# A change to a kernel

A Trainium2 kernel in Tile. Each change is traced through the code before it is run; then its result is given, and at the end why.

## The inputs

From the reference program:

~~~python
D_MODEL = 1024
BATCH = 1
SEQ = 512
DEPTH = 2
CHUNK = 64
Q_BLOCK = 128
N_MIXERS = 2
ATTN_HEADS = 8
ATTN_HEAD_DIM = 64
ATTN_WIDTH = ATTN_HEADS * 2 * ATTN_HEAD_DIM
ROPE_DIM = ATTN_HEAD_DIM // 4
ROPE_THETA = 500000.0
CONV_WIDTH = 3
CONV_CH = D_MODEL
D_FF = -(-8 * D_MODEL // (3 * 256)) * 256
ALPHA = (2 * DEPTH) ** 0.25
BETA = (8 * DEPTH) ** -0.25
N_ATTN_LAYERS = (DEPTH + 1) // 2
N_CONV_LAYERS = DEPTH // 2
LN_EPS = 1e-5
NEG_INF = -1e30
kernel_name = "hybrid_diffattn_shortconv_deepnorm"
_drawn_inputs = setup_inputs
def setup_inputs(seed: int = 0) -> dict:
    key = jax.random.key(seed)
    ks = jax.random.split(key, 18)
    f32 = jnp.float32
    def nrm(k, shape, scale):
        return jax.random.normal(k, shape, f32) * scale
    NA, NC, Dh = N_ATTN_LAYERS, N_CONV_LAYERS, ATTN_HEAD_DIM
    return {
        'x': nrm(ks[0], (BATCH, SEQ, D_MODEL), 1.0),
        'attn_w_qkv': nrm(ks[1], (NA, D_MODEL, 3 * ATTN_WIDTH), D_MODEL ** -0.5),
        'attn_w_o': nrm(ks[2], (NA, ATTN_WIDTH, D_MODEL), ATTN_WIDTH ** -0.5 * BETA),
        'attn_lambda_q1': nrm(ks[3], (NA, Dh), 0.1),
        'attn_lambda_k1': nrm(ks[4], (NA, Dh), 0.1),
        'attn_lambda_q2': nrm(ks[5], (NA, Dh), 0.1),
        'attn_lambda_k2': nrm(ks[6], (NA, Dh), 0.1),
        'attn_subln_g': 1.0 + nrm(ks[7], (NA, 2 * Dh), 0.02),
        'conv_w_in': nrm(ks[8], (NC, D_MODEL, 3 * CONV_CH), D_MODEL ** -0.5),
        'conv_w': nrm(ks[9], (NC, CONV_WIDTH, CONV_CH), CONV_WIDTH ** -0.5),
        'conv_w_out': nrm(ks[10], (NC, CONV_CH, D_MODEL), CONV_CH ** -0.5 * BETA),
        'ffn_w_gate': nrm(ks[11], (DEPTH, D_MODEL, D_FF), D_MODEL ** -0.5),
        'ffn_w_up': nrm(ks[12], (DEPTH, D_MODEL, D_FF), D_MODEL ** -0.5),
        'ffn_w_down': nrm(ks[13], (DEPTH, D_FF, D_MODEL), D_FF ** -0.5 * BETA),
        'ln1_g': 1.0 + nrm(ks[14], (DEPTH, D_MODEL), 0.02),
        'ln1_b': nrm(ks[15], (DEPTH, D_MODEL), 0.02),
        'ln2_g': 1.0 + nrm(ks[16], (DEPTH, D_MODEL), 0.02),
        'ln2_b': nrm(ks[17], (DEPTH, D_MODEL), 0.02),
    }
def setup_inputs(seed=0):
    import zlib
    import numpy as np
    out = dict(_drawn_inputs(seed))
    spreads = {}
    factors = {'attn_lambda_q1': 6.489,
     'attn_lambda_k1': 4.713,
     'attn_lambda_q2': 8.0,
     'attn_subln_g': 8.0}
    for name, (base, spread) in spreads.items():
        noise = np.random.default_rng([zlib.crc32(name.encode()), seed]).standard_normal(out[name].shape)
        drawn = base * np.exp(spread * noise) if base else spread * noise
        out[name] = __import__('jax').numpy.asarray(drawn.astype(out[name].dtype))
    for name, factor in factors.items():
        out[name] = (out[name] * factor).astype(out[name].dtype)
    return out
~~~

## The kernel

This version passes the check below.

~~~python
import math
from contextlib import ExitStack
import numpy as np
import concourse.bass as bass
import concourse.tile as tile
from concourse import mybir
from concourse._compat import with_exitstack
from concourse.masks import make_identity
F32 = mybir.dt.float32
F32R = mybir.dt.float32r
AF = mybir.ActivationFunctionType
ALU = mybir.AluOpType
AX = mybir.AxisListType
P = 128
S = 512
D = 1024
H = 8
DH = 64
DFF = 2816
NT = S // P
KD = D // P
KF = DFF // P
ALPHA = 4.0 ** 0.25
EPS = 1e-5
LAM0 = 0.8 - 0.6 * math.exp(-0.3 * 0)
NEG = -1e30
DOWN_GROUPS = (2, 4, 4, 4, 4, 4)
PROJ_GROUPS = (4, 4)
@with_exitstack
def trunk(ctx: ExitStack, tc: tile.TileContext, t: dict):
    nc = tc.nc
    const = ctx.enter_context(tc.tile_pool(name="const", bufs=1))
    act = ctx.enter_context(tc.tile_pool(name="act", bufs=1))
    wpool = ctx.enter_context(tc.tile_pool(name="wpool", bufs=2))
    work = ctx.enter_context(tc.tile_pool(name="work", bufs=2))
    small = ctx.enter_context(tc.tile_pool(name="small", bufs=6))
    psum = ctx.enter_context(tc.tile_pool(name="psum", bufs=8, space=bass.MemoryType.PSUM))
    def bank(name):
        return psum.tile([P, 512], F32, tag="ps", name=name)
    def split(hi, lo, src, scale=None):
        if scale is None:
            nc.scalar.copy(hi, src)
            nc.vector.tensor_tensor(lo, src, hi.bitcast(F32), op=ALU.subtract)
        else:
            nc.scalar.activation(hi, src, AF.Copy, scale=scale)
            nc.vector.scalar_tensor_tensor(
                lo, src, scale, hi.bitcast(F32), op0=ALU.mult, op1=ALU.subtract
            )
    def weights(src, k, n, name):
        raw = wpool.tile([P, k, n], F32, tag="raw", name=f"raw_{name}")
        nc.sync.dma_start(raw, src)
        hi = wpool.tile([P, k, n], F32R, tag="whi", name=f"whi_{name}")
        lo = wpool.tile([P, k, n], F32R, tag="wlo", name=f"wlo_{name}")
        split(hi, lo, raw)
        return hi, lo
    def mm3(out, lhs, rhs, first, last):
        (lh, ll), (rh, rl) = lhs, rhs
        nc.tensor.matmul(out, lh, rh, start=first, stop=False)
        nc.tensor.matmul(out, lh, rl, start=False, stop=False)
        nc.tensor.matmul(out, ll, rh, start=False, stop=last)
    ident = const.tile([P, P], F32, name="ident")
    make_identity(nc, ident)
    mhalf = const.tile([P, 4], F32, name="mhalf")
    nc.gpsimd.memset(mhalf, -0.5)
    def rsqrt(out, in_):
        nc.gpsimd.tensor_tensor(out, in_, mhalf[:, : out.shape[-1]], op=ALU.pow)
    res = act.tile([P, NT, D], F32, name="res")
    def new_xT(name):
        hi = act.tile([P, KD, S], F32R, tag="xT_hi", name=f"{name}_hi")
        lo = act.tile([P, KD, S], F32R, tag="xT_lo", name=f"{name}_lo")
        return hi, lo
    def load_norm(g, b, name):
        gt = work.tile([P, D], F32, tag="ln_g", name=f"g_{name}", bufs=1)
        bt = work.tile([P, D], F32, tag="ln_b", name=f"b_{name}", bufs=1)
        nc.sync.dma_start(gt, g.partition_broadcast(P))
        nc.sync.dma_start(bt, b.partition_broadcast(P))
        return gt, bt
    def norm_tile(tt, stats, gb, xT, out, name):
        g, b = gb
        r = res[:, tt, :]
        mv = small.tile([P, 2], F32, tag="mv", name=f"mv_{name}_{tt}")
        nc.vector.bn_aggr(mv, stats)
        ve = small.tile([P, 1], F32, tag="ve", name=f"ve_{name}_{tt}")
        nc.vector.tensor_scalar_add(ve, mv[:, 1:2], EPS)
        rstd = small.tile([P, 1], F32, tag="rstd", name=f"rstd_{name}_{tt}")
        rsqrt(rstd, ve)
        nc.vector.scalar_tensor_tensor(r, r, mv[:, 0:1], g, op0=ALU.subtract, op1=ALU.mult)
        for hf in range(2):
            sl = slice(hf * 512, (hf + 1) * 512)
            nc.vector.scalar_tensor_tensor(
                r[:, sl], r[:, sl], rstd, b[:, sl], op0=ALU.mult, op1=ALU.add
            )
            if out is not None:
                nc.sync.dma_start(out[tt * P : (tt + 1) * P, sl], r[:, sl])
                continue
            tp = bank(f"tp_{name}_{tt}_{hf}")
            for j in range(4):
                nc.tensor.transpose(
                    tp[:, j * P : (j + 1) * P], r[:, hf * 512 + j * P : hf * 512 + (j + 1) * P], ident
                )
            ks = slice(hf * 4, hf * 4 + 4)
            ts = slice(tt * P, (tt + 1) * P)
            split(xT[0][:, ks, ts], xT[1][:, ks, ts], tp.rearrange("p (k q) -> p k q", k=4))
    def project_norm(lhs, w, groups, gb, xT, out, name):
        offs = [sum(groups[:i]) for i in range(len(groups))]
        kt_all = sum(groups)
        tail = len(groups) - 2
        stats = [
            small.tile([P, 2, 6], F32, tag="stats", name=f"st_{name}_{tt}") for tt in range(NT)
        ]
        def lhs_of(k, tt):
            ts = slice(tt * P, (tt + 1) * P)
            return lhs[0][:, k, ts], lhs[1][:, k, ts]
        for hf in range(2):
            sl = slice(hf * 512, (hf + 1) * 512)
            ps = [bank(f"o_{name}_{hf}_{tt}") for tt in range(NT)]
            wt = []
            for gi, n in enumerate(groups):
                wg = weights(w[:, hf, offs[gi] : offs[gi] + n, :], n, 512, f"{name}_{hf}_{gi}")
                wt.append(wg)
                if hf == 1 and gi >= tail:
                    continue
                for j in range(n):
                    k = offs[gi] + j
                    for tt in range(NT):
                        mm3(ps[tt], lhs_of(k, tt), (wg[0][:, j, :], wg[1][:, j, :]),
                            k == 0, k == kt_all - 1)
            for tt in range(NT):
                if hf == 1:
                    for gi in range(tail, len(groups)):
                        for j in range(groups[gi]):
                            k = offs[gi] + j
                            mm3(ps[tt], lhs_of(k, tt), (wt[gi][0][:, j, :], wt[gi][1][:, j, :]),
                                k == 0, k == kt_all - 1)
                r = res[:, tt, sl]
                nc.vector.scalar_tensor_tensor(r, r, ALPHA, ps[tt], op0=ALU.mult, op1=ALU.add)
                nc.vector.bn_stats(stats[tt][:, hf, :], r)
                if hf == 1:
                    norm_tile(tt, stats[tt], gb, xT, out, name)
    xT = new_xT("x0")
    with ExitStack() as actx:
        attn = actx.enter_context(tc.tile_pool(name="attn", bufs=1))
        ahead = actx.enter_context(tc.tile_pool(name="ahead", bufs=2))
        v_sb = attn.tile([P, NT, D], F32, name="v_sb")
        oT = (
            attn.tile([P, H, S], F32R, name="oT_hi"),
            attn.tile([P, H, S], F32R, name="oT_lo"),
        )
        tabs = attn.tile([P, 4, S], F32, name="tabs")
        lam4 = attn.tile([P, 4, DH], F32, name="lam4")
        gsub = attn.tile([P, 1], F32, name="gsub")
        for k in range(KD):
            raw = ahead.tile([P, S], F32, tag="sw", name=f"xraw_{k}")
            nc.sync.dma_start(raw, t["xT"][:, k, :])
            split(xT[0][:, k, :], xT[1][:, k, :], raw)
        for ch in range(2):
            ps = [bank(f"v_{ch}_{tt}") for tt in range(NT)]
            for kg in range(4):
                wg = weights(t["wv"][:, ch, 2 * kg : 2 * kg + 2, :], 2, 512, f"v{ch}_{kg}")
                for j in range(2):
                    k = 2 * kg + j
                    for tt in range(NT):
                        ts = slice(tt * P, (tt + 1) * P)
                        mm3(ps[tt], (xT[0][:, k, ts], xT[1][:, k, ts]),
                            (wg[0][:, j, :], wg[1][:, j, :]), k == 0, k == KD - 1)
            for tt in range(NT):
                nc.scalar.copy(v_sb[:, tt, ch * 512 : (ch + 1) * 512], ps[tt])
        nc.sync.dma_start(tabs, t["rope"])
        nc.sync.dma_start(lam4, t["lam"].partition_broadcast(P))
        nc.sync.dma_start(gsub, t["subg"])
        nc.sync.dma_start(res, t["x"].rearrange("(t p) d -> p t d", p=P))
        nc.vector.tensor_scalar_mul(gsub, gsub, 1.0 - LAM0)
        ldot = attn.tile([P, 2], F32, name="ldot")
        lprod = attn.tile([P, 2, DH], F32, name="lprod")
        nc.vector.tensor_tensor(lprod, lam4[:, 0::2, :], lam4[:, 1::2, :], op=ALU.mult)
        nc.vector.reduce_sum(ldot, lprod, axis=AX.X)
        nc.scalar.activation(ldot, ldot, AF.Exp)
        nlam = attn.tile([P, 1], F32, name="nlam")
        nc.vector.tensor_tensor(nlam, ldot[:, 1:2], ldot[:, 0:1], op=ALU.subtract)
        nc.vector.tensor_scalar_add(nlam, nlam, -LAM0)
        swap = [i + 8 if i < 8 else i - 8 if i < 16 else i for i in range(32)]
        def project_qk(h):
            wg = weights(t["wqk"][h], KD, 256, f"qk{h}")
            out = []
            for i, nm in enumerate("qk"):
                ps = bank(f"{nm}_{h}")
                for k in range(KD):
                    cs = slice(i * P, (i + 1) * P)
                    mm3(ps, (wg[0][:, k, cs], wg[1][:, k, cs]),
                        (xT[0][:, k, :], xT[1][:, k, :]), k == 0, k == KD - 1)
                sw = ahead.tile([P, S], F32, tag="sw", name=f"sw_{nm}{h}")
                nc.vector.stream_shuffle(sw, ps, swap)
                rot = ahead.tile([P, S], F32, tag=f"rot{nm}", name=f"rot_{nm}{h}")
                nc.vector.tensor_tensor(rot, ps, tabs[:, 2 * i, :], op=ALU.mult)
                nc.gpsimd.tensor_tensor(sw, sw, tabs[:, 2 * i + 1, :], op=ALU.mult)
                nc.vector.tensor_tensor(rot, rot, sw, op=ALU.add)
                hi = ahead.tile([P, S], F32R, tag=f"hi{nm}", name=f"hi_{nm}{h}")
                lo = ahead.tile([P, S], F32R, tag=f"lo{nm}", name=f"lo_{nm}{h}")
                split(hi, lo, rot)
                out.append((rot, hi, lo))
            return out
        def scores(h, qk):
            (q, q_hi, q_lo), (k, k_hi, k_lo) = qk
            maps = []
            for qt in range(NT):
                n = (qt + 1) * P
                qs = slice(qt * P, (qt + 1) * P)
                ps = [bank(f"s_{h}_{qt}_{c}") for c in range(2)]
                rows = [slice(c * DH, (c + 1) * DH) for c in range(2)]
                if qt == 0:
                    for c in range(2):
                        nc.tensor.matmul(ps[c][:, :n], q[rows[c], qs], k[rows[c], :n], start=True, stop=True)
                else:
                    for step, (a, b) in enumerate(((q_hi, k_hi), (q_hi, k_lo), (q_lo, k_hi))):
                        for c in range(2):
                            nc.tensor.matmul(ps[c][:, :n], a[rows[c], qs], b[rows[c], :n],
                                             start=step == 0, stop=step == 2)
                pr = []
                for c in range(2):
                    nc.vector.memset(ps[c][:DH, n - DH : n], NEG)
                    nm = small.tile([P, 1], F32, tag="nm", name=f"nm_{h}_{qt}_{c}")
                    nc.vector.tensor_reduce(nm, ps[c][:, :n], axis=AX.X, op=ALU.max, negate=True)
                    pc = ahead.tile([P, S], F32, tag=f"p{c}", name=f"p_{h}_{qt}_{c}")
                    sm = small.tile([P, 1], F32, tag="sm", name=f"sm_{h}_{qt}_{c}")
                    nc.scalar.activation(pc[:, :n], ps[c][:, :n], AF.Exp, bias=nm, accum_out=sm)
                    rs = small.tile([P, 1], F32, tag=f"rs{c}", name=f"rs_{h}_{qt}_{c}")
                    nc.vector.reciprocal(rs, sm)
                    pr.append((pc, rs))
                (p0, r0), (p1, r1) = pr
                nc.vector.tensor_scalar(p1[:, :n], p1[:, :n], r1, nlam, op0=ALU.mult, op1=ALU.mult)
                am = ahead.tile([P, S], F32, tag="am", name=f"am_{h}_{qt}", bufs=4)
                nc.vector.scalar_tensor_tensor(am[:, :n], p0[:, :n], r0, p1[:, :n], op0=ALU.mult, op1=ALU.add)
                maps.append(am)
            return maps
        def values(h, maps):
            hs = slice(h * P, (h + 1) * P)
            ops = bank(f"o_{h}")
            for qt in range(NT):
                n = (qt + 1) * P
                tp = bank(f"aT_{h}_{qt}")
                for kb in range(qt + 1):
                    nc.tensor.transpose(tp[:, kb * P : (kb + 1) * P], maps[qt][:, kb * P : (kb + 1) * P], ident)
                aT = ahead.tile([P, S], F32, tag="aT", name=f"aTs_{h}_{qt}")
                if qt % 2:
                    nc.vector.tensor_copy(aT[:, :n], tp[:, :n])
                else:
                    nc.scalar.copy(aT[:, :n], tp[:, :n])
                for kb in range(qt + 1):
                    nc.tensor.matmul(ops[:, qt * P : (qt + 1) * P], aT[:, kb * P : (kb + 1) * P],
                                     v_sb[:, kb, hs], start=kb == 0, stop=kb == qt)
            sq = ahead.tile([P, S], F32, tag="sq", name=f"sq_{h}", bufs=1)
            nc.scalar.activation(sq, ops, AF.Square)
            ms = small.tile([P, NT], F32, tag="ms", name=f"ms_{h}")
            nc.vector.reduce_sum(ms, sq.rearrange("p (t e) -> p t e", t=NT), axis=AX.X)
            nc.vector.tensor_scalar(ms, ms, 1.0 / P, EPS, op0=ALU.mult, op1=ALU.add)
            rr = small.tile([P, NT], F32, tag="rr", name=f"rr_{h}")
            rsqrt(rr, ms)
            on = ahead.tile([P, NT, P], F32, tag="on", name=f"on_{h}", bufs=1)
            nc.vector.tensor_tensor(on, ops.rearrange("p (t e) -> p t e", t=NT),
                                    rr.unsqueeze(2).broadcast_to([P, NT, P]), op=ALU.mult)
            tp = bank(f"oT_{h}")
            for qt in range(NT):
                nc.tensor.transpose(tp[:, qt * P : (qt + 1) * P], on[:, qt, :], ident)
            split(oT[0][:, h, :], oT[1][:, h, :], tp, scale=gsub)
        qk = {}
        maps = {}
        for h in range(H + 2):
            if h < H:
                qk[h] = project_qk(h)
            if 0 <= h - 1 < H:
                maps[h - 1] = scores(h - 1, qk.pop(h - 1))
            if 0 <= h - 2 < H:
                values(h - 2, maps.pop(h - 2))
        gb = load_norm(t["ln1_g"][0:1, :], t["ln1_b"][0:1, :], "a0")
        xT1 = new_xT("x1")
        project_norm(oT, t["wo"], PROJ_GROUPS, gb, xT1, None, "wo")
    def swiglu(i, xT, xT_next, out):
        with ExitStack() as fctx:
            ffn = fctx.enter_context(tc.tile_pool(name=f"ffn{i}", bufs=1))
            fwork = fctx.enter_context(tc.tile_pool(name=f"fwork{i}", bufs=2))
            hT = (
                ffn.tile([P, KF, S], F32R, name=f"hT_hi{i}"),
                ffn.tile([P, KF, S], F32R, name=f"hT_lo{i}"),
            )
            def part(ps, wg, ts):
                for j in range(2):
                    cs = slice(j * P, (j + 1) * P)
                    for k in range(KD):
                        mm3(ps[j][:, ts], (wg[0][:, k, cs], wg[1][:, k, cs]),
                            (xT[0][:, k, ts], xT[1][:, k, ts]), k == 0, k == KD - 1)
            def finish(ft, ps):
                sg = fwork.tile([P, S], F32, tag="sg", name=f"sg{i}_{ft}")
                nc.scalar.activation(sg, ps[0], AF.Silu)
                nc.vector.tensor_tensor(sg, sg, ps[1], op=ALU.mult)
                split(hT[0][:, ft, :], hT[1][:, ft, :], sg)
            lead = 2
            wgs, pss = [], []
            for ft in range(lead):
                wgs.append(weights(t["wgu"][i, ft], KD, 256, f"gu{i}_{ft}"))
                pss.append([bank(f"gu{i}_{ft}_{j}") for j in range(2)])
                part(pss[ft], wgs[ft], slice(0, 256))
            for ft in range(lead):
                part(pss[ft], wgs[ft], slice(256, 512))
                finish(ft, pss[ft])
            for ft in range(lead, KF):
                wg = weights(t["wgu"][i, ft], KD, 256, f"gu{i}_{ft}")
                ps = [bank(f"gu{i}_{ft}_{j}") for j in range(2)]
                part(ps, wg, slice(0, S))
                finish(ft, ps)
            gb = load_norm(t["ln2_g"][i : i + 1, :], t["ln2_b"][i : i + 1, :], f"f{i}")
            project_norm(hT, t["wdn"][i], DOWN_GROUPS, gb, xT_next, out, f"dn{i}")
    xT2 = new_xT("x2")
    swiglu(0, xT1, xT2, None)
    with ExitStack() as cctx:
        cv = cctx.enter_context(tc.tile_pool(name="cv", bufs=1))
        cwork = cctx.enter_context(tc.tile_pool(name="cwork", bufs=2))
        zT = (
            cv.tile([P, KD, S], F32R, name="zT_hi"),
            cv.tile([P, KD, S], F32R, name="zT_lo"),
        )
        wc = cv.tile([P, KD, 3], F32, name="wc")
        nc.sync.dma_start(wc, t["wconv"])
        def cweights(ct):
            return [weights(t["win"][ct][:, 4 * g : 4 * g + 4, :], 4, 384, f"in{ct}_{g}") for g in range(2)]
        def cpart(ps, wgs, ts):
            for k in range(KD):
                wg, j = wgs[k // 4], k % 4
                for i in range(3):
                    cs = slice(i * P, (i + 1) * P)
                    mm3(ps[i][:, ts], (wg[0][:, j, cs], wg[1][:, j, cs]),
                        (xT2[0][:, k, ts], xT2[1][:, k, ts]), k == 0, k == KD - 1)
        def cfinish(ct, ps):
            cg = cwork.tile([P, S], F32, tag="cg", name=f"cg_{ct}")
            nc.scalar.copy(cg, ps[1])
            u = cwork.tile([P, S + 2], F32, tag="u", name=f"u_{ct}")
            nc.gpsimd.memset(u[:, 0:2], 0.0)
            nc.vector.tensor_tensor(u[:, 2:], cg, ps[2], op=ALU.mult)
            y = cwork.tile([P, S], F32, tag="y", name=f"y_{ct}")
            nc.scalar.activation(y, u[:, 0:S], AF.Copy, scale=wc[:, ct, 0:1])
            for j in (1, 2):
                nc.vector.scalar_tensor_tensor(y, u[:, j : j + S], wc[:, ct, j : j + 1], y,
                                               op0=ALU.mult, op1=ALU.add)
            nc.vector.tensor_tensor(y, y, ps[0], op=ALU.mult)
            split(zT[0][:, ct, :], zT[1][:, ct, :], y)
        w0 = cweights(0)
        ps0 = [bank(f"in0_{i}") for i in range(3)]
        cpart(ps0, w0, slice(0, 256))
        cpart(ps0, w0, slice(256, 512))
        cfinish(0, ps0)
        for ct in range(1, KD):
            w = cweights(ct)
            ps = [bank(f"in{ct}_{i}") for i in range(3)]
            cpart(ps, w, slice(0, S))
            cfinish(ct, ps)
        gb = load_norm(t["ln1_g"][1:2, :], t["ln1_b"][1:2, :], "c1")
        xT3 = new_xT("x3")
        project_norm(zT, t["wco"], PROJ_GROUPS, gb, xT3, None, "wco")
    swiglu(1, xT3, None, t["out"])
def _rope():
    pos = np.arange(S, dtype=np.float32)
    inv = np.float32(500000.0) ** (-np.arange(0, 16, 2, dtype=np.float32) / np.float32(16))
    ang = (pos[:, None] * inv[None, :].astype(np.float32)).astype(np.float32)
    cos, sin = np.cos(ang).T, np.sin(ang).T
    c = np.ones((64, S), np.float32)
    s = np.zeros((64, S), np.float32)
    c[:8], c[8:16] = cos, cos
    s[:8], s[8:16] = -sin, sin
    c, s = np.concatenate([c, c]), np.concatenate([s, s])
    k = np.float32(DH ** -0.5)
    return np.ascontiguousarray(np.stack([c * k, s * k, c, s], axis=1).astype(np.float32))
def kernel(**inputs):
    import concourse.bacc as bacc
    from concourse.bass_utils import run_bass_kernel_spmd
    a = {k: np.asarray(v) for k, v in inputs.items()}
    def rows(w):
        return w.reshape(-1, P, w.shape[-1]).transpose(1, 0, 2)
    def halves(w):
        return w.reshape(-1, P, 2, 512).transpose(1, 2, 0, 3)
    qkv = a["attn_w_qkv"][0]
    qk = np.stack([qkv[:, :D].reshape(D, H, P), qkv[:, D : 2 * D].reshape(D, H, P)], axis=2)
    win = a["conv_w_in"][0].reshape(KD, P, 3, KD, P).transpose(3, 1, 0, 2, 4)
    gu = np.stack([a["ffn_w_gate"].reshape(2, KD, P, KF, P), a["ffn_w_up"].reshape(2, KD, P, KF, P)], axis=4)
    arrays = {
        "x": a["x"][0],
        "xT": rows(a["x"][0].T),
        "wv": halves(qkv[:, 2 * D :]),
        "wqk": qk.reshape(KD, P, H, 2 * P).transpose(2, 1, 0, 3),
        "wo": halves(a["attn_w_o"][0]),
        "lam": np.stack([a["attn_lambda_q1"], a["attn_lambda_k1"], a["attn_lambda_q2"], a["attn_lambda_k2"]], axis=1),
        "subg": a["attn_subln_g"][0][:, None],
        "rope": _rope(),
        "win": win.reshape(KD, P, KD, 3 * P),
        "wconv": a["conv_w"][0].reshape(3, KD, P).transpose(2, 1, 0),
        "wco": halves(a["conv_w_out"][0]),
        "wgu": gu.transpose(0, 3, 2, 1, 4, 5).reshape(2, KF, P, KD, 2 * P),
        "wdn": np.stack([halves(a["ffn_w_down"][i]) for i in range(2)]),
        "ln1_g": a["ln1_g"], "ln1_b": a["ln1_b"], "ln2_g": a["ln2_g"], "ln2_b": a["ln2_b"],
    }
    arrays = {f"in_{k}": np.ascontiguousarray(v) for k, v in arrays.items()}
    nc = bacc.Bacc("TRN2", target_bir_lowering=False, num_devices=1, dynamic_dma_scratch_size=1024)
    t = {
        k[3:]: nc.dram_tensor(k, v.shape, mybir.dt.from_np(v.dtype), kind="ExternalInput").ap()
        for k, v in arrays.items()
    }
    t["out"] = nc.dram_tensor("out_y", (S, D), F32, kind="ExternalOutput").ap()
    with tile.TileContext(nc) as tc:
        trunk(tc, t)
    r = run_bass_kernel_spmd(nc, [arrays], core_ids=[0])
    return r.results[0]["out_y"].reshape(1, S, D)
~~~

## The check

Each version is built for the chip and then run in the instruction-level simulator with its race detector on. The run must end, and the outputs must be finite and agree with the reference within bounds. A version can fail by a data race, a semaphore race, a deadlock, NaN or inf, wrong values, a read of memory that it has not written, or a refusal by the build. The simulator fills memory that was never written with NaN and refuses most reads of bytes that still belong to an earlier tile. Tile gives a tile its slot at its first write; tiles of one tag take their slots in the order in which the code first writes them, while other ready work may be reordered; a deadlock over slots is found when the kernel is built.

## Change 1, to the kernel above

~~~diff
--- before.py
+++ after.py
@@ -84,59 +84,75 @@
         nc.vector.tensor_scalar_add(ve, mv[:, 1:2], EPS)
         rstd = small.tile([P, 1], F32, tag="rstd", name=f"rstd_{name}_{tt}")
         rsqrt(rstd, ve)
-        nc.vector.scalar_tensor_tensor(r, r, mv[:, 0:1], g, op0=ALU.subtract, op1=ALU.mult)
         for hf in range(2):
             sl = slice(hf * 512, (hf + 1) * 512)
+            nc.vector.scalar_tensor_tensor(
+                r[:, sl], r[:, sl], mv[:, 0:1], g[:, sl], op0=ALU.subtract, op1=ALU.mult
+            )
             nc.vector.scalar_tensor_tensor(
                 r[:, sl], r[:, sl], rstd, b[:, sl], op0=ALU.mult, op1=ALU.add
             )
             if out is not None:
                 nc.sync.dma_start(out[tt * P : (tt + 1) * P, sl], r[:, sl])
-                continue
-            tp = bank(f"tp_{name}_{tt}_{hf}")
-            for j in range(4):
-                nc.tensor.transpose(
-                    tp[:, j * P : (j + 1) * P], r[:, hf * 512 + j * P : hf * 512 + (j + 1) * P], ident
-                )
-            ks = slice(hf * 4, hf * 4 + 4)
-            ts = slice(tt * P, (tt + 1) * P)
-            split(xT[0][:, ks, ts], xT[1][:, ks, ts], tp.rearrange("p (k q) -> p k q", k=4))
-    def project_norm(lhs, w, groups, gb, xT, out, name):
+        def turn():
+            for hf in range(2):
+                tp = bank(f"tp_{name}_{tt}_{hf}")
+                for j in range(4):
+                    c = hf * 512 + j * P
+                    nc.tensor.transpose(tp[:, j * P : (j + 1) * P], r[:, c : c + P], ident)
+                ks = slice(hf * 4, hf * 4 + 4)
+                ts = slice(tt * P, (tt + 1) * P)
+                split(xT[0][:, ks, ts], xT[1][:, ks, ts], tp.rearrange("p (k q) -> p k q", k=4))
+        return turn if out is None else (lambda: None)
+    def project_norm(lhs, w, groups, gb, xT, out, name, early=None):
         offs = [sum(groups[:i]) for i in range(len(groups))]
-        kt_all = sum(groups)
+        last = sum(groups) - 1
         tail = len(groups) - 2
         stats = [
             small.tile([P, 2, 6], F32, tag="stats", name=f"st_{name}_{tt}") for tt in range(NT)
         ]
-        def lhs_of(k, tt):
+        turns = []
+        def group(hf, gi):
+            return weights(
+                w[:, hf, offs[gi] : offs[gi] + groups[gi], :], groups[gi], 512, f"{name}_{hf}_{gi}"
+            )
+        def step(ps, wg, gi, j, tt):
+            k = offs[gi] + j
             ts = slice(tt * P, (tt + 1) * P)
-            return lhs[0][:, k, ts], lhs[1][:, k, ts]
-        for hf in range(2):
-            sl = slice(hf * 512, (hf + 1) * 512)
-            ps = [bank(f"o_{name}_{hf}_{tt}") for tt in range(NT)]
-            wt = []
+            mm3(ps[tt], (lhs[0][:, k, ts], lhs[1][:, k, ts]), (wg[0][:, j, :], wg[1][:, j, :]),
+                k == 0, k == last)
+        def residual(ps, hf, tt):
+            r = res[:, tt, hf * 512 : (hf + 1) * 512]
+            nc.vector.scalar_tensor_tensor(r, r, ALPHA, ps[tt], op0=ALU.mult, op1=ALU.add)
+            nc.vector.bn_stats(stats[tt][:, hf, :], r)
+        ps = [bank(f"o_{name}_0_{tt}") for tt in range(NT)]
+        if early is not None:
+            early(ps, group, step)
+        else:
             for gi, n in enumerate(groups):
-                wg = weights(w[:, hf, offs[gi] : offs[gi] + n, :], n, 512, f"{name}_{hf}_{gi}")
-                wt.append(wg)
-                if hf == 1 and gi >= tail:
-                    continue
+                wg = group(0, gi)
                 for j in range(n):
-                    k = offs[gi] + j
                     for tt in range(NT):
-                        mm3(ps[tt], lhs_of(k, tt), (wg[0][:, j, :], wg[1][:, j, :]),
-                            k == 0, k == kt_all - 1)
-            for tt in range(NT):
-                if hf == 1:
-                    for gi in range(tail, len(groups)):
-                        for j in range(groups[gi]):
-                            k = offs[gi] + j
-                            mm3(ps[tt], lhs_of(k, tt), (wt[gi][0][:, j, :], wt[gi][1][:, j, :]),
-                                k == 0, k == kt_all - 1)
-                r = res[:, tt, sl]
-                nc.vector.scalar_tensor_tensor(r, r, ALPHA, ps[tt], op0=ALU.mult, op1=ALU.add)
-                nc.vector.bn_stats(stats[tt][:, hf, :], r)
-                if hf == 1:
-                    norm_tile(tt, stats[tt], gb, xT, out, name)
+                        step(ps, wg, gi, j, tt)
+        for tt in range(NT):
+            residual(ps, 0, tt)
+        ps = [bank(f"o_{name}_1_{tt}") for tt in range(NT)]
+        wt = []
+        for gi, n in enumerate(groups):
+            wt.append(group(1, gi))
+            if gi < tail:
+                for j in range(n):
+                    for tt in range(NT):
+                        step(ps, wt[gi], gi, j, tt)
+        for tt in range(NT):
+            for gi in range(tail, len(groups)):
+                for j in range(groups[gi]):
+                    step(ps, wt[gi], gi, j, tt)
+            if turns:
+                turns[-1]()
+            residual(ps, 1, tt)
+            turns.append(norm_tile(tt, stats[tt], gb, xT, out, name))
+        return turns[-1]
     xT = new_xT("x0")
     with ExitStack() as actx:
         attn = actx.enter_context(tc.tile_pool(name="attn", bufs=1))
@@ -149,105 +165,128 @@
         tabs = attn.tile([P, 4, S], F32, name="tabs")
         lam4 = attn.tile([P, 4, DH], F32, name="lam4")
         gsub = attn.tile([P, 1], F32, name="gsub")
+        ldot = attn.tile([P, 2], F32, name="ldot")
+        lprod = attn.tile([P, 2, DH], F32, name="lprod")
+        nlam = attn.tile([P, 1], F32, name="nlam")
         for k in range(KD):
             raw = ahead.tile([P, S], F32, tag="sw", name=f"xraw_{k}")
             nc.sync.dma_start(raw, t["xT"][:, k, :])
             split(xT[0][:, k, :], xT[1][:, k, :], raw)
-        for ch in range(2):
-            ps = [bank(f"v_{ch}_{tt}") for tt in range(NT)]
-            for kg in range(4):
-                wg = weights(t["wv"][:, ch, 2 * kg : 2 * kg + 2, :], 2, 512, f"v{ch}_{kg}")
-                for j in range(2):
-                    k = 2 * kg + j
-                    for tt in range(NT):
-                        ts = slice(tt * P, (tt + 1) * P)
-                        mm3(ps[tt], (xT[0][:, k, ts], xT[1][:, k, ts]),
-                            (wg[0][:, j, :], wg[1][:, j, :]), k == 0, k == KD - 1)
-            for tt in range(NT):
-                nc.scalar.copy(v_sb[:, tt, ch * 512 : (ch + 1) * 512], ps[tt])
-        nc.sync.dma_start(tabs, t["rope"])
-        nc.sync.dma_start(lam4, t["lam"].partition_broadcast(P))
-        nc.sync.dma_start(gsub, t["subg"])
-        nc.sync.dma_start(res, t["x"].rearrange("(t p) d -> p t d", p=P))
-        nc.vector.tensor_scalar_mul(gsub, gsub, 1.0 - LAM0)
-        ldot = attn.tile([P, 2], F32, name="ldot")
-        lprod = attn.tile([P, 2, DH], F32, name="lprod")
-        nc.vector.tensor_tensor(lprod, lam4[:, 0::2, :], lam4[:, 1::2, :], op=ALU.mult)
-        nc.vector.reduce_sum(ldot, lprod, axis=AX.X)
-        nc.scalar.activation(ldot, ldot, AF.Exp)
-        nlam = attn.tile([P, 1], F32, name="nlam")
-        nc.vector.tensor_tensor(nlam, ldot[:, 1:2], ldot[:, 0:1], op=ALU.subtract)
-        nc.vector.tensor_scalar_add(nlam, nlam, -LAM0)
+            if k == 0:
+                first = [weights(t["wqk"][0][:, 0:2, :], 2, 256, "qk0_0")]
+            elif k % 2 == 0:
+                first.append(weights(t["wqk"][0][:, k : k + 2, :], 2, 256, f"qk0_{k // 2}"))
+        def consts():
+            nc.sync.dma_start(tabs, t["rope"])
+            nc.sync.dma_start(lam4, t["lam"].partition_broadcast(P))
+            nc.sync.dma_start(gsub, t["subg"])
+            nc.sync.dma_start(res, t["x"].rearrange("(t p) d -> p t d", p=P))
+            nc.vector.tensor_scalar_mul(gsub, gsub, 1.0 - LAM0)
+            nc.vector.tensor_tensor(lprod, lam4[:, 0::2, :], lam4[:, 1::2, :], op=ALU.mult)
+            nc.vector.reduce_sum(ldot, lprod, axis=AX.X)
+            nc.scalar.activation(ldot, ldot, AF.Exp)
+            nc.vector.tensor_tensor(nlam, ldot[:, 1:2], ldot[:, 0:1], op=ALU.subtract)
+            nc.vector.tensor_scalar_add(nlam, nlam, -LAM0)
         swap = [i + 8 if i < 8 else i - 8 if i < 16 else i for i in range(32)]
+        qk = {h: {} for h in range(H)}
+        maps = {h: [None] * NT for h in range(H)}
+        heads = {}
+        def rotate(h, i, ps):
+            nm = "qk"[i]
+            sw = ahead.tile([P, S], F32, tag="sw", name=f"sw_{nm}{h}")
+            nc.vector.stream_shuffle(sw, ps, swap)
+            rot = ahead.tile([P, S], F32, tag=f"rot{nm}", name=f"rot_{nm}{h}")
+            nc.vector.tensor_tensor(rot, ps, tabs[:, 2 * i, :], op=ALU.mult)
+            nc.gpsimd.tensor_tensor(sw, sw, tabs[:, 2 * i + 1, :], op=ALU.mult)
+            nc.vector.tensor_tensor(rot, rot, sw, op=ALU.add)
+            hi = ahead.tile([P, S], F32R, tag=f"hi{nm}", name=f"hi_{nm}{h}")
+            lo = ahead.tile([P, S], F32R, tag=f"lo{nm}", name=f"lo_{nm}{h}")
+            split(hi, lo, rot)
+            qk[h][nm] = (rot, hi, lo)
         def project_qk(h):
-            wg = weights(t["wqk"][h], KD, 256, f"qk{h}")
-            out = []
-            for i, nm in enumerate("qk"):
-                ps = bank(f"{nm}_{h}")
-                for k in range(KD):
-                    cs = slice(i * P, (i + 1) * P)
-                    mm3(ps, (wg[0][:, k, cs], wg[1][:, k, cs]),
+            state = {}
+            def part(i, kp):
+                if h == 0:
+                    state["w"] = first[kp]
+                elif (i, kp) == (1, 0):
+                    state["w"] = weights(t["wqk"][h], KD, 256, f"qk{h}")
+                if kp == 0:
+                    state["ps", i] = bank(f"{'qk'[i]}_{h}")
+                ps, wg = state["ps", i], state["w"]
+                cs = slice(i * P, (i + 1) * P)
+                for k in (2 * kp, 2 * kp + 1):
+                    j = k % 2 if h == 0 else k
+                    mm3(ps, (wg[0][:, j, cs], wg[1][:, j, cs]),
                         (xT[0][:, k, :], xT[1][:, k, :]), k == 0, k == KD - 1)
-                sw = ahead.tile([P, S], F32, tag="sw", name=f"sw_{nm}{h}")
-                nc.vector.stream_shuffle(sw, ps, swap)
-                rot = ahead.tile([P, S], F32, tag=f"rot{nm}", name=f"rot_{nm}{h}")
-                nc.vector.tensor_tensor(rot, ps, tabs[:, 2 * i, :], op=ALU.mult)
-                nc.gpsimd.tensor_tensor(sw, sw, tabs[:, 2 * i + 1, :], op=ALU.mult)
-                nc.vector.tensor_tensor(rot, rot, sw, op=ALU.add)
-                hi = ahead.tile([P, S], F32R, tag=f"hi{nm}", name=f"hi_{nm}{h}")
-                lo = ahead.tile([P, S], F32R, tag=f"lo{nm}", name=f"lo_{nm}{h}")
-                split(hi, lo, rot)
-                out.append((rot, hi, lo))
-            return out
-        def scores(h, qk):
-            (q, q_hi, q_lo), (k, k_hi, k_lo) = qk
-            maps = []
-            for qt in range(NT):
-                n = (qt + 1) * P
-                qs = slice(qt * P, (qt + 1) * P)
-                ps = [bank(f"s_{h}_{qt}_{c}") for c in range(2)]
-                rows = [slice(c * DH, (c + 1) * DH) for c in range(2)]
-                if qt == 0:
+                if kp == 3:
+                    rotate(h, i, ps)
+            order = [(i, kp) for kp in range(4) for i in (1, 0)] if h == 0 else [
+                (i, kp) for i in (1, 0) for kp in range(4)]
+            return [lambda i=i, kp=kp: part(i, kp) for i, kp in order]
+        def project_v(pair, th):
+            state = {}
+            def part(u, half):
+                tt = 2 * th + u
+                if (u, half) == (0, 0):
+                    state["ps"] = bank(f"v_{pair}_{th}")
+                    if th == 0:
+                        heads[pair] = weights(t["wv"][pair], KD, 256, f"v{pair}")
+                ps, wg = state["ps"], heads[pair]
+                ts = slice(tt * P, (tt + 1) * P)
+                for k in range(4 * half, 4 * half + 4):
+                    mm3(ps[:, u * 256 : (u + 1) * 256], (xT[0][:, k, ts], xT[1][:, k, ts]),
+                        (wg[0][:, k, :], wg[1][:, k, :]), k == 0, k == KD - 1)
+                if (u, half) == (1, 1):
+                    nc.scalar.copy(v_sb[:, 2 * th : 2 * th + 2, pair * 256 : (pair + 1) * 256],
+                                   ps.rearrange("p (t e) -> p t e", t=2))
+            return [lambda u=u, half=half: part(u, half) for u in range(2) for half in range(2)]
+        def scores(h, qt):
+            (q, q_hi, q_lo), (k, k_hi, k_lo) = qk[h]["q"], qk[h]["k"]
+            n = (qt + 1) * P
+            qs = slice(qt * P, (qt + 1) * P)
+            ps = [bank(f"s_{h}_{qt}_{c}") for c in range(2)]
+            rows = [slice(c * DH, (c + 1) * DH) for c in range(2)]
+            if qt == 0:
+                for c in range(2):
+                    nc.tensor.matmul(ps[c][:, :n], q[rows[c], qs], k[rows[c], :n], start=True, stop=True)
+            else:
+                for step, (a, b) in enumerate(((q_hi, k_hi), (q_hi, k_lo), (q_lo, k_hi))):
                     for c in range(2):
-                        nc.tensor.matmul(ps[c][:, :n], q[rows[c], qs], k[rows[c], :n], start=True, stop=True)
-                else:
-                    for step, (a, b) in enumerate(((q_hi, k_hi), (q_hi, k_lo), (q_lo, k_hi))):
-                        for c in range(2):
-                            nc.tensor.matmul(ps[c][:, :n], a[rows[c], qs], b[rows[c], :n],
-                                             start=step == 0, stop=step == 2)
-                pr = []
-                for c in range(2):
-                    nc.vector.memset(ps[c][:DH, n - DH : n], NEG)
-                    nm = small.tile([P, 1], F32, tag="nm", name=f"nm_{h}_{qt}_{c}")
-                    nc.vector.tensor_reduce(nm, ps[c][:, :n], axis=AX.X, op=ALU.max, negate=True)
-                    pc = ahead.tile([P, S], F32, tag=f"p{c}", name=f"p_{h}_{qt}_{c}")
-                    sm = small.tile([P, 1], F32, tag="sm", name=f"sm_{h}_{qt}_{c}")
-                    nc.scalar.activation(pc[:, :n], ps[c][:, :n], AF.Exp, bias=nm, accum_out=sm)
-                    rs = small.tile([P, 1], F32, tag=f"rs{c}", name=f"rs_{h}_{qt}_{c}")
-                    nc.vector.reciprocal(rs, sm)
-                    pr.append((pc, rs))
-                (p0, r0), (p1, r1) = pr
-                nc.vector.tensor_scalar(p1[:, :n], p1[:, :n], r1, nlam, op0=ALU.mult, op1=ALU.mult)
-                am = ahead.tile([P, S], F32, tag="am", name=f"am_{h}_{qt}", bufs=4)
-                nc.vector.scalar_tensor_tensor(am[:, :n], p0[:, :n], r0, p1[:, :n], op0=ALU.mult, op1=ALU.add)
-                maps.append(am)
-            return maps
-        def values(h, maps):
-            hs = slice(h * P, (h + 1) * P)
-            ops = bank(f"o_{h}")
-            for qt in range(NT):
-                n = (qt + 1) * P
-                tp = bank(f"aT_{h}_{qt}")
-                for kb in range(qt + 1):
-                    nc.tensor.transpose(tp[:, kb * P : (kb + 1) * P], maps[qt][:, kb * P : (kb + 1) * P], ident)
-                aT = ahead.tile([P, S], F32, tag="aT", name=f"aTs_{h}_{qt}")
-                if qt % 2:
-                    nc.vector.tensor_copy(aT[:, :n], tp[:, :n])
-                else:
-                    nc.scalar.copy(aT[:, :n], tp[:, :n])
-                for kb in range(qt + 1):
-                    nc.tensor.matmul(ops[:, qt * P : (qt + 1) * P], aT[:, kb * P : (kb + 1) * P],
-                                     v_sb[:, kb, hs], start=kb == 0, stop=kb == qt)
+                        nc.tensor.matmul(ps[c][:, :n], a[rows[c], qs], b[rows[c], :n],
+                                         start=step == 0, stop=step == 2)
+            pr = []
+            for c in range(2):
+                nc.vector.memset(ps[c][:DH, n - DH : n], NEG)
+                nm = small.tile([P, 1], F32, tag="nm", name=f"nm_{h}_{qt}_{c}")
+                nc.vector.tensor_reduce(nm, ps[c][:, :n], axis=AX.X, op=ALU.max, negate=True)
+                pc = ahead.tile([P, S], F32, tag=f"p{c}", name=f"p_{h}_{qt}_{c}")
+                sm = small.tile([P, 1], F32, tag="sm", name=f"sm_{h}_{qt}_{c}")
+                nc.scalar.activation(pc[:, :n], ps[c][:, :n], AF.Exp, bias=nm, accum_out=sm)
+                rs = small.tile([P, 1], F32, tag=f"rs{c}", name=f"rs_{h}_{qt}_{c}")
+                nc.vector.reciprocal(rs, sm)
+                pr.append((pc, rs))
+            (p0, r0), (p1, r1) = pr
+            nc.vector.tensor_scalar(p1[:, :n], p1[:, :n], r1, nlam, op0=ALU.mult, op1=ALU.mult)
+            am = ahead.tile([P, S], F32, tag="am", name=f"am_{h}_{qt}", bufs=3)
+            nc.vector.scalar_tensor_tensor(am[:, :n], p0[:, :n], r0, p1[:, :n], op0=ALU.mult, op1=ALU.add)
+            maps[h][qt] = am
+        def turn_map(h, qt):
+            n = (qt + 1) * P
+            tp = bank(f"aT_{h}_{qt}")
+            for kb in range(qt + 1):
+                nc.tensor.transpose(tp[:, kb * P : (kb + 1) * P], maps[h][qt][:, kb * P : (kb + 1) * P], ident)
+            aT = ahead.tile([P, S], F32, tag="aT", name=f"aTs_{h}_{qt}")
+            nc.scalar.copy(aT[:, :n], tp[:, :n])
+            maps[h][qt] = aT
+        def values(h, qt):
+            if qt == 0:
+                heads["o", h] = bank(f"o_{h}")
+            ops = heads["o", h]
+            for kb in range(qt + 1):
+                nc.tensor.matmul(ops[:, qt * P : (qt + 1) * P], maps[h][qt][:, kb * P : (kb + 1) * P],
+                                 v_sb[:, kb, h * P : (h + 1) * P], start=kb == 0, stop=kb == qt)
+            if qt < NT - 1:
+                return
             sq = ahead.tile([P, S], F32, tag="sq", name=f"sq_{h}", bufs=1)
             nc.scalar.activation(sq, ops, AF.Square)
             ms = small.tile([P, NT], F32, tag="ms", name=f"ms_{h}")
@@ -258,23 +297,49 @@
             on = ahead.tile([P, NT, P], F32, tag="on", name=f"on_{h}", bufs=1)
             nc.vector.tensor_tensor(on, ops.rearrange("p (t e) -> p t e", t=NT),
                                     rr.unsqueeze(2).broadcast_to([P, NT, P]), op=ALU.mult)
+            heads["n", h] = on
+        def turn_head(h):
             tp = bank(f"oT_{h}")
             for qt in range(NT):
-                nc.tensor.transpose(tp[:, qt * P : (qt + 1) * P], on[:, qt, :], ident)
+                nc.tensor.transpose(tp[:, qt * P : (qt + 1) * P], heads["n", h][:, qt, :], ident)
             split(oT[0][:, h, :], oT[1][:, h, :], tp, scale=gsub)
-        qk = {}
-        maps = {}
-        for h in range(H + 2):
-            if h < H:
-                qk[h] = project_qk(h)
-            if 0 <= h - 1 < H:
-                maps[h - 1] = scores(h - 1, qk.pop(h - 1))
-            if 0 <= h - 2 < H:
-                values(h - 2, maps.pop(h - 2))
+        def attend(h):
+            steps = {i: [] for i in range(14)}
+            for qt, i in zip(range(NT), (0, 1, 2, 3)):
+                steps[i].append(lambda qt=qt: scores(h, qt))
+            for qt, i in zip(range(NT), (4, 5, 7, 9)):
+                steps[i].append(lambda qt=qt: turn_map(h, qt))
+            for qt, i in zip(range(NT), (6, 7, 9, 11)):
+                steps[i].append(lambda qt=qt: values(h, qt))
+            return steps
+        for h in range(H):
+            parts = project_qk(h) + project_v(h // 2, h % 2)
+            steps = attend(h - 1) if h else {}
+            for i, part in enumerate(parts):
+                part()
+                if h == 0 and i == 3:
+                    consts()
+                for f in steps.get(i, ()):
+                    f()
+                if i == 2 and h >= 2:
+                    turn_head(h - 2)
+        def early(ps, group, step):
+            steps = attend(H - 1)
+            wgs = [group(0, 0), group(0, 1)]
+            parts = [(h, th) for h in range(H) for th in range(2)]
+            for i, (h, th) in enumerate(parts):
+                if i == 14:
+                    turn_head(H - 1)
+                for tt in (2 * th, 2 * th + 1):
+                    step(ps, wgs[h // 4], h // 4, h % 4, tt)
+                for f in steps.get(i, ()):
+                    f()
+                if i == 2:
+                    turn_head(H - 2)
         gb = load_norm(t["ln1_g"][0:1, :], t["ln1_b"][0:1, :], "a0")
         xT1 = new_xT("x1")
-        project_norm(oT, t["wo"], PROJ_GROUPS, gb, xT1, None, "wo")
-    def swiglu(i, xT, xT_next, out):
+        turn = project_norm(oT, t["wo"], PROJ_GROUPS, gb, xT1, None, "wo", early)
+    def swiglu(i, xT, turn, xT_next, out):
         with ExitStack() as fctx:
             ffn = fctx.enter_context(tc.tile_pool(name=f"ffn{i}", bufs=1))
             fwork = fctx.enter_context(tc.tile_pool(name=f"fwork{i}", bufs=2))
@@ -299,6 +364,8 @@
                 wgs.append(weights(t["wgu"][i, ft], KD, 256, f"gu{i}_{ft}"))
                 pss.append([bank(f"gu{i}_{ft}_{j}") for j in range(2)])
                 part(pss[ft], wgs[ft], slice(0, 256))
+                if ft == 0:
+                    turn()
             for ft in range(lead):
                 part(pss[ft], wgs[ft], slice(256, 512))
                 finish(ft, pss[ft])
@@ -308,9 +375,9 @@
                 part(ps, wg, slice(0, S))
                 finish(ft, ps)
             gb = load_norm(t["ln2_g"][i : i + 1, :], t["ln2_b"][i : i + 1, :], f"f{i}")
-            project_norm(hT, t["wdn"][i], DOWN_GROUPS, gb, xT_next, out, f"dn{i}")
+            return project_norm(hT, t["wdn"][i], DOWN_GROUPS, gb, xT_next, out, f"dn{i}")
     xT2 = new_xT("x2")
-    swiglu(0, xT1, xT2, None)
+    turn = swiglu(0, xT1, turn, xT2, None)
     with ExitStack() as cctx:
         cv = cctx.enter_context(tc.tile_pool(name="cv", bufs=1))
         cwork = cctx.enter_context(tc.tile_pool(name="cwork", bufs=2))
@@ -345,6 +412,7 @@
         w0 = cweights(0)
         ps0 = [bank(f"in0_{i}") for i in range(3)]
         cpart(ps0, w0, slice(0, 256))
+        turn()
         cpart(ps0, w0, slice(256, 512))
         cfinish(0, ps0)
         for ct in range(1, KD):
@@ -354,8 +422,8 @@
             cfinish(ct, ps)
         gb = load_norm(t["ln1_g"][1:2, :], t["ln1_b"][1:2, :], "c1")
         xT3 = new_xT("x3")
-        project_norm(zT, t["wco"], PROJ_GROUPS, gb, xT3, None, "wco")
-    swiglu(1, xT3, None, t["out"])
+        turn = project_norm(zT, t["wco"], PROJ_GROUPS, gb, xT3, None, "wco")
+    swiglu(1, xT3, turn, None, t["out"])
 def _rope():
     pos = np.arange(S, dtype=np.float32)
     inv = np.float32(500000.0) ** (-np.arange(0, 16, 2, dtype=np.float32) / np.float32(16))
@@ -383,7 +451,7 @@
     arrays = {
         "x": a["x"][0],
         "xT": rows(a["x"][0].T),
-        "wv": halves(qkv[:, 2 * D :]),
+        "wv": qkv[:, 2 * D :].reshape(KD, P, 4, 2 * P).transpose(2, 1, 0, 3),
         "wqk": qk.reshape(KD, P, H, 2 * P).transpose(2, 1, 0, 3),
         "wo": halves(a["attn_w_o"][0]),
         "lam": np.stack([a["attn_lambda_q1"], a["attn_lambda_k1"], a["attn_lambda_q2"], a["attn_lambda_k2"]], axis=1),
~~~

### Trace

1. Hunks in order.
- `norm_tile`: the subtract and gain run per half; the transposes move into a returned `turn()`.
- `project_norm`: split into `group`, `step`, `residual`; an `early` hook; turns are deferred by one tile; tags `raw`/`whi`/`wlo`, `ps`, `stats`.
- x load loop: four `weights` calls build `first` (tags `raw`, `whi`, `wlo`, pool `wpool`, `bufs=2`), interleaved with the `xT` splits.
- `consts()`: the loads of `tabs`, `lam4`, `gsub`, `res` become a call at `h == 0, i == 3`.
- `project_qk`, `project_v`: cut into parts; V goes to one bank per (pair, th), two 256-column groups; `heads[pair]` keeps V weights over two heads.
- `scores`, `turn_map`, `values`: per `qt`; `turn_head`: per head; `am` drops to `bufs=3`; `aT` keeps 2 slots.
- The driver loop and `early` interleave all of these.
- `swiglu` and conv call `turn()` after the first 0:256 part; `wv` is re-laid as [4, 128, 8, 256].

2. `first` and the weight tags. `whi` and `wlo` have 2 slots each. The loop `for k in range(KD)` writes, in code order:
- k=0: split `xT[:,0]`, then `whi_qk0_0` (slot A).
- k=1: split `xT[:,1]`.
- k=2: split `xT[:,2]`, then `whi_qk0_1` (slot B).
- k=3, k=4: splits of `xT[:,3]`, `xT[:,4]`, then `whi_qk0_2`, which needs slot A.
- k=6: `whi_qk0_3` needs slot B.

Question: does the release of slot A depend on something that waits for slot A? Its readers are `part(1,0)` and `part(0,0)` of head 0: `for k in (2 * kp, 2 * kp + 1)` gives k=0,1, with operands `first[0]`, `xT[:,0]`, `xT[:,1]` and banks `k_0`, `q_0`. All of these are available before k=4, and all 8 banks are free. The matmuls come later in the code, but ready work may be reordered, so they can be placed ahead of the blocked split. Slot B is released by kp=1 (k=2,3) in the same way. `first[2]` readers need `xT[:,4]`, `xT[:,5]`; the `xraw` tiles use tag `sw`, released by their own splits, independent of `whi`. `raw_qk0_3` waits for `raw_qk0_1`, whose split has slot B. No cycle forms here.

3. Weight tags in the head loop. Write order after `first`: v0 (h=0, part 8), qk1, qk2, v1, qk3, qk4, v2, ..., qk7, wo_0_0, wo_0_1.
- v0 takes the slot of `first[2]`, last read in part 5 of h=0.
- qk1 takes the slot of `first[3]`, last read in part 7. v0 stays live through parts 8–11 of h=1 (`heads[pair]`, th=1): two live.
- qk2 is written at h=2 part 0; v0 and qk1 are both finished.
- v1 beside qk2, then qk3 after qk2's part 7: two live.
- wo_0_0, wo_0_1 follow qk7 and v3, both last read in h=7.

In `part`, the order `(1,0)..(1,3),(0,0)..` makes `(i, kp) == (1, 0)` the first call, so `state["w"]` is set before use. Two slots suffice.

4. `consts()` runs after part 3 of h=0. `rotate` first reads `tabs` at `kp == 3`, parts 6 and 7. `nlam` is first read in `scores(0, 0)` at h=1, `gsub` in `turn_head(0)` at h=2, `res` in `residual`. Each write precedes its read.

5. Tag `am`, 3 slots. `scores(h,0..3)` sit at i=0,1,2,3; `turn_map(h,0)` at i=4. The fourth `am` needs the slot of `am_h_0`, released by the transposes of `turn_map(h,0)`. Those need `am_h_0`, `ident` and bank `aT_h_0` of tag `ps`. Tiles of one tag are first written in code order, so every earlier `ps` tile must have a slot first, and a bank must remain. That turns on the count in steps 6 and 7. Meanwhile `p0`, `p1` have 2 slots: `p_h_2` waits for `am_h_0` to be written, `p_h_3` for `am_h_1`; both have slots. The exp of qt=3 therefore frees banks `s_h_3_*` without `am_h_3`.

6. Banks in the main loop, iteration h=2. Entering: `o_0` was closed at i=11 of h=1 by `sq` and `on`. Write order: `k_2`, `s_1_0_*`, `s_1_1_*`, `s_1_2_*`, `oT_0`, `s_1_3_*`, `q_2`, `aT_1_0`. Score banks free after the exp; `oT_0` after its split; `k_2` after `rotate`, whose `rotk`, `hik` tiles have head 1 and head 2 live, 2 slots. Long-lived at i=4: `q_2` alone. `aT_1_0` gets a bank, the transposes run, and `am_1_3` is written. Later peak: `q_2` or `v_1_0`, `o_1`, one `aT`: well under 8.

7. Banks in `early`. `ps[0]`, `ps[1]` are written at i=0, `ps[2]`, `ps[3]` at i=1, and held until `residual`. Four banks remain. `s_7_0_*` take two at i=0; `s_7_1_*` take the last two; `s_7_2_*` follow the exps of qt=0; `oT_6`, `s_7_3_*` follow in turn. Each release needs only a `p` slot, shown free in step 5 (`nm`, `sm` have 6 slots). `aT_7_0` then finds a bank. From i=6: 4 + `o_7` + one `aT` = 6; `o_7` closes at i=11; `oT_7` at i=14. The count holds.

8. Tag `aT`, 2 slots. aT0 at i=4, aT1 at i=5, `values(0)` at i=6 frees aT0, aT2 at i=7 before `values(1)`, aT3 at i=9 after `values(1)`. `maps[h][qt] = aT` is set before each `values`. `on` has one slot: `on_h` is written at i=11, and `turn_head` of the previous head read the slot at i=2.

9. Reads of `oT` and `v_sb`. In `early`, part i uses head i//2: head 6 at i=12,13 after `turn_head(6)` at i=2; head 7 at i=14,15 after `if i == 14: turn_head(H - 1)`, which precedes the steps. Heads 0–5 were turned at h=2..7. `values(0, qt)` in iteration 1 runs at i=6,7,9,11. `v_sb` tokens 0–1 of pair 0 came from h=0; tokens 2–3 are copied in part 11 of h=1 (`(u, half) == (1, 1)`). But `values(0, 2)` sits at i=9: `for kb in range(qt + 1)` gives kb=0,1,2, and reads `v_sb[:, 2, 0:128]`. `project_v(0, 1)` writes `v_sb[:, 2:4, 0:256]` only in part index 8+3=11. In code order the read at i=9 comes first, so it has no earlier writer; the copy is ordered after it. No other line writes those bytes: the old V block before the head loop is removed. `values(0,3)` at i=11 follows `part()` and is covered. The same gap recurs for heads 2, 4, 6.

10. Remaining places. V bank: group u=0 ends (half 1) before u=1 starts with `start=True`; the Trainium skill, "PSUM — Partial Sum Buffer", states that this clears bits and leaves data. The deferred `turn()` writes tokens 384:512 after a part reading 0:256, before the 256:512 parts. `wv[pair]` is [128, 8, 256], columns pair·256, matching the copy.

11. Weighing. The slot suspicions of steps 2 and 5 close only through reordering, so a deadlock at build is possible but not shown. The read in step 9 is certain on every schedule: `values(0, 2)` reads `v_sb[:, 2, 0:128]` before any write. `v_sb` sits in the first scoped pool, so the bytes are either never written (NaN into `o_0`) or refused at the read. The forecast is a read of unwritten memory, with NaN as the nearest alternative report.

Verdict before the run: it reads memory that it has not written, or goes out of bounds (chance of passing: 2 in 100).

### Result

The version read memory that it had not written, or went out of bounds.

~~~text
RuntimeError: Attempt to read data for sbuf tensor v_sb_89 (id: 11) accessed memory that's uninitialized
~~~

## Trying a fix

Step 9 already found this fault. The uninitialized tensor `v_sb` (allocated as `v_sb_89`) is read by `values(0, 2)` at i=9, before the copy in part 11 of h=1. The repair must put `values(h, 2)` after that copy for every even head; `attend` schedules them all.

~~~diff
--- before.py
+++ after.py
@@ -310,5 +310,5 @@
             for qt, i in zip(range(NT), (4, 5, 7, 9)):
                 steps[i].append(lambda qt=qt: turn_map(h, qt))
-            for qt, i in zip(range(NT), (6, 7, 9, 11)):
+            for qt, i in zip(range(NT), (6, 7, 11, 11)):
                 steps[i].append(lambda qt=qt: values(h, qt))
             return steps
~~~

At i=11 `part()` runs before the steps, so tokens 2 and 3 of the pair are copied before both `values(h, 2)` and `values(h, 3)`. The two `aT` slots still suffice: `aT` 2 takes the slot freed at i=6, `aT` 3 the one freed at i=7. `o_h` still closes at i=11, so the bank counts stand. The build was already reached past; a wrong value or race in the later deferred turns, hidden so far, is the remaining risk. Chance of passing: 90 in 100.

The patched version passed the check.

The patched version passed, which confirms that running `values(h, 2)` after part 11 cures the fault for all even heads; it was not run on a chip. No deadlock, race or wrong value showed behind it. The patch gives up the spacing between the last two `values` steps. Heads 1, 3, 5 and 7 lose it too, although their V is complete before `attend` runs, so `attend` could keep i=9 for odd `h`.

## Why change 1 failed

The rule comes from the code and the message: in a Tile kernel, most reads of a tile, such as this matmul's read of `v_sb`, need a write placed before them in code order. Before the change, the whole V block stood ahead of the head loop, so every slice of `v_sb` had its writer before any head was read.

The code shows that a chip would be harmed too: in the four even heads, the outputs of tokens 256:384 would take whatever bytes SBUF held as the V rows of tokens 256:384 (not run).

The trace in hindsight. Step 9 decided it, and it holds.

The results settle two doubts of step 11. The failing version was built and ran, so the slot suspicions of steps 2, 5 and 7 gave no deadlock at build. The simulator refused the read itself and did not carry NaN into `o_0`. The trace named no second fault, and the pass of the patched version showed none. The recurrence for heads 2, 4 and 6 follows from the code; no run showed it alone, since the first refusal ended the failing run and the patch moved the step for every head.

To carry over. When a producer loop is cut into parts and interleaved with its consumers by index tables, list for each consumer step the slices that it reads and the part index that writes each slice. Check the middle steps as well as the first and the last.
